# A change to a kernel

A Trainium2 kernel in Tile. Each change is traced through the code before it is run; then its result is given, and at the end why.

## The inputs

From the reference program:

~~~python
D_MODEL = 1024
BATCH = 1
SEQ = 512
DEPTH = 2
CHUNK = 64
N_EVEN = (DEPTH + 1) // 2
N_ODD = DEPTH // 2
EPS = 1e-6
LN_EPS = 1e-5
ROPE_THETA = 10000.0
CONV_DIM = D_MODEL
CONV_WIDTH = 31
RWKV_HEAD = 64
RWKV_HEADS = D_MODEL // RWKV_HEAD
RWKV_DIM = RWKV_HEADS * RWKV_HEAD
LORA_DIM = 64
GN_EPS = 64e-5
ATT_HEADS = 16
ATT_HEAD_DIM = 128
ATT_DIM = ATT_HEADS * ATT_HEAD_DIM
IDX_HEADS = 8
IDX_HEAD_DIM = 64
TOPK_MAX = 256
Q_BLOCK = 128
EVEN_SIZES = (CONV_DIM, CONV_DIM, CONV_DIM,
              RWKV_DIM, RWKV_DIM, RWKV_DIM,
              LORA_DIM, LORA_DIM, RWKV_DIM)
EVEN_COLS = sum(EVEN_SIZES)
EVEN_OUT = CONV_DIM + RWKV_DIM
ODD_SIZES = (ATT_DIM, ATT_HEAD_DIM, ATT_HEAD_DIM,
             IDX_HEADS * IDX_HEAD_DIM, IDX_HEAD_DIM, IDX_HEADS,
             ATT_DIM)
ODD_COLS = sum(ODD_SIZES)
N_MIXERS = 2
N_LRU_LAYERS = (DEPTH + 1) // 2
N_FOX_LAYERS = DEPTH // 2
LRU_WIDTH = 1536
LRU_BLOCKS = 12
LRU_BLOCK_W = LRU_WIDTH // LRU_BLOCKS
CONV_WIDTH_2 = 4
def setup_inputs(seed=0):
    out = dict(first_inputs(seed))
    for name, value in second_inputs(seed + 1).items():
        if name != "x":
            out[name + "_2"] = value
    return out
def setup_inputs(seed=0):
    import zlib
    import numpy as np
    out = dict(_drawn_inputs(seed))
    spreads = {}
    factors = {'rwkv_mu_lora': 3.111, 'rwkv_w_up': 4.76, 'lru_ba_2': 35.212, 'lru_bx_2': 8.0}
    for name, (base, spread) in spreads.items():
        noise = np.random.default_rng([zlib.crc32(name.encode()), seed]).standard_normal(out[name].shape)
        drawn = base * np.exp(spread * noise) if base else spread * noise
        out[name] = __import__('jax').numpy.asarray(drawn.astype(out[name].dtype))
    for name, factor in factors.items():
        out[name] = (out[name] * factor).astype(out[name].dtype)
    return out
~~~

## The kernel

This version passes the check below. Parts that the changes do not touch are left out, as marked.

~~~python
import contextlib
import math
from contextlib import ExitStack
import concourse.bass as bass
import concourse.tile as tile
from concourse import mybir
from concourse._compat import with_exitstack
F = mybir.dt.float32
R = mybir.dt.float32r
B16 = mybir.dt.bfloat16
I32 = mybir.dt.int32
AF = mybir.ActivationFunctionType
OP = mybir.AluOpType
AX = mybir.AxisListType.X
PSUM = bass.MemoryType.PSUM
P = 128
S = 512
D = 1024
ND = D // P
NT = S // P
EPS = 1e-6
LN_EPS = 1e-5
GN_EPS = 64e-5
E05 = math.exp(-0.5)
C = 64
NCH = S // C
# ... lines 27 to 39 left out
def cols(t, n=ND):
    return [t[:, i:i + 1] for i in range(n)]
class Ctx:
    def __init__(self, ctx, tc):
# ... lines 44 to 47 left out
        self.wp = en(tc.tile_pool(name="wp", bufs=1))
        self.keep = en(tc.tile_pool(name="keep", bufs=1))
        self.dram = en(tc.tile_pool(name="dram", bufs=1, space=bass.MemoryType.DRAM))
        self.sb = self.psp = None
        self.slots, self.pslots = {}, {}
        self.ahead = {}
        self.cb = {}
    def name(self, s):
        self.n += 1
        return f"{s}{self.n}"
    @contextlib.contextmanager
    def layer(self, name, ps, **slots):
        self.slots, self.pslots = slots, ps
        with self.tc.tile_pool(name=name, bufs=1) as self.sb:
            with self.tc.tile_pool(name=name + "p", bufs=1, space=PSUM) as self.psp:
                yield
    def t(self, tag="s", shape=(P, S), dt=F, bufs=None):
        n = self.name(tag)
        pool = self.keep if tag in KEEP else self.sb
        return pool.tile(list(shape), dt, name=n, tag=tag, bufs=bufs or KEEP.get(tag) or self.slots[tag])
    def one(self, name, shape, dt=F):
        return self.sb.tile(list(shape), dt, name=self.name(name))
    def ps(self, tag="mm"):
        return self.psp.tile([P, S], F, name=self.name("ps"), tag=tag, bufs=self.pslots[tag])
    def load_consts(self, ins):
        nc, cp = self.nc, self.const
        self.ins = ins
        self.vec = cp.tile([P, NVEC], F, name="vec")
        nc.sync.dma_start(out=self.vec, in_=ins["vec"])
        self.ident = cp.tile([P, P], F, name="ident")
        nc.sync.dma_start(out=self.ident, in_=ins["ident"])
        self.ones = cp.tile([P, P], F, name="ones")
        nc.vector.memset(self.ones, 1.0)
    def load(self, name, shape):
        t = self.one(name, shape)
        self.nc.sync.dma_start(out=t, in_=self.ins[name])
        return t
    def bias(self, v):
        if v not in self.cb:
            t = self.const.tile([P, 1], F, name=self.name("cb"))
            self.nc.vector.memset(t, float(v))
            self.cb[v] = t
        return self.cb[v]
# ... lines 91 to 100 stand in the diff
        if got:
            return got
        nc = self.nc
        raw = self.wp.tile([P, 8, P], F, name=self.name("wr"), tag="wr", bufs=3)
        nc.sync.dma_start(out=raw[:, :kn], in_=self.ins[key][idx][:, k0:k0 + kn])
        h = self.wp.tile([P, 8, P], R, name=self.name("wh"), tag="wh", bufs=2)
        l = self.wp.tile([P, 8, P], R, name=self.name("wl"), tag="wl", bufs=2)
        nc.scalar.copy(h[:, :kn], raw[:, :kn])
        nc.gpsimd.tensor_tensor(out=l[:, :kn], in0=raw[:, :kn], in1=h[:, :kn].bitcast(F), op=OP.subtract)
        return h, l
    def prefetch(self, key, idx, k0=0, kn=8):
        self.ahead[key, idx, k0] = self.wsplit(key, idx, k0, kn)
    def mm3(self, ps, w, x, first=True, last=True):
# ... lines 114 to 120 stand in the diff
        while i < len(ct):
            g = ct[i:i + group]
            group = 1
            i += len(g)
            pss = [self.ps() for _ in g]
            for k0 in range(0, KT, 8):
                kn = min(8, KT - k0)
                w = [self.wsplit(key, (*sub, c), k0, kn) for c in g]
                for k in range(kn):
                    for p, (h, l) in zip(pss, w):
                        self.mm3(p, (h[:, k], l[:, k]), xs[k0 + k], k0 + k == 0, k0 + k == KT - 1)
            for c, p in zip(g, pss):
# ... lines 133 to 139 stand in the diff
                    sl = slice(t * P, (t + 1) * P)
                    for k in range(2):
                        x = [z[:, sl] for z in xs[2 * k2 + k]]
                        self.mm3(pss[t], x, [z[:, k] for z in w], k2 + k == 0, 2 * k2 + k == len(xs) - 1)
            for t in range(NT):
                evac(g, t, pss[t])
    def split(self, src, tag, scale=None):
        nc = self.nc
        h, l = self.t(tag, dt=R), self.t(tag, dt=R)
        self.split_to(src, h, l, scale)
        return h, l
    def split_to(self, src, h, l, scale=None):
        nc = self.nc
        if scale is None:
            nc.scalar.copy(h, src)
            nc.vector.tensor_tensor(out=l, in0=src, in1=h.bitcast(F), op=OP.subtract)
        else:
            nc.scalar.mul(h, src, scale)
            nc.vector.scalar_tensor_tensor(out=l, in0=src, scalar=scale, in1=h.bitcast(F), op0=OP.mult, op1=OP.subtract)
    def bcast_tok(self, r, tag):
        d = self.t("dg", (P, NT, P), bufs=1)
        self.nc.vector.tensor_tensor(out=d, in0=self.ident.unsqueeze(1).to_broadcast([P, NT, P]), in1=r.unsqueeze(2).to_broadcast([P, NT, P]), op=OP.mult)
        p = self.ps(tag)
        self.nc.tensor.matmul(p, lhsT=self.ones, rhs=d.rearrange("p a b -> p (a b)"), start=True, stop=True)
        return p
    def col(self, n=NT):
        return self.t("col", (P, n), bufs=8)
    def normed(self, xT, r, g, shift=None):
        out = []
# ... lines 169 to 182 stand in the diff
    def add(self, x):
        K, nc = self.K, self.K.nc
        sq = K.t(self.tags[0] if self.i in (0, ND - 1) else self.tags[1])
        nc.scalar.activation(sq, x, AF.Square, scale=1.0 if self.g is None else self.g[self.i])
        if self.i == 0:
            self.acc = sq
        elif self.i == ND - 1:
            self.last = sq
# ... lines 191 to 193 left out
    def finish(self, tag):
        K, mm = self.K, self.K.nc.tensor.matmul
        p = K.ps(tag)
        for t in range(NT):
            sl = slice(t * P, (t + 1) * P)
            mm(p[:, t:t + 1], lhsT=self.acc[:, sl], rhs=K.ones[:, 0:1], start=True, stop=False)
            mm(p[:, t:t + 1], lhsT=self.last[:, sl], rhs=K.ones[:, 0:1], start=False, stop=True)
        return p[:, :NT]
def rms_cols(K, s):
    r = K.col()
    K.nc.scalar.activation(r, s, AF.Sqrt, scale=1.0 / D, bias=K.bias(EPS))
# ... lines 205 to 209 left out
    nc.scalar.activation(t, t, AF.Exp, scale=-1.0)
# ... lines 211 to 220 left out
class Ada:
    def __init__(self, K, l):
        self.K, self.l = K, l
# ... lines 224 to 230 stand in the diff
            c = K.cs[:, k:k + 1]
            for o in range(0, w, S):
                s = slice(o, o + S)
                if k == 0:
# ... lines 235 to 249 stand in the diff
    mm = nc.tensor.matmul
    W = "even_w_in"
    VAL, GLU, AG, CR, CKK, CVV, CWA, BG = 0, 8, 16, 24, 32, 40, 48, 49
    v3 = lambda z: z.rearrange("p (c t) -> p c t", t=C)
    p4 = lambda z: z[:, :256].rearrange("p (c t) -> p c t", t=C)
    hs = lambda b: slice(64 * b, 64 * b + 64)
    K.cs = K.const.tile([P, ND], F, name="cs")
# ... lines 257 to 265 stand in the diff
            xT.append(x)
# ... lines 267 to 277 stand in the diff
        up = K.load("rwkv_up", (P, D))
        tiny = K.one("tiny", (P, 72))
        ommu, ka2, ka3, wa2, cb2 = tiny[:, 0:25], tiny[:, 25:33], tiny[:, 33:41], tiny[:, 41:57], tiny[:, 57:65]
# ... lines 281 to 301 left out
        def head_sums(sqs, f):
# ... lines 303 to 309 left out
            for t in range(NT):
                nc.tensor.transpose(p[:8, t * P:(t + 1) * P], r[:, 8 * t:8 * t + 8], K.ident)
            o = K.t("hs", (8, S), bufs=1)
            nc.scalar.copy(o, p[:8])
            return o
        def head_bcast(r8, j):
            p = K.ps("t")
            mm(p, lhsT=ind8[:, j * P:(j + 1) * P], rhs=r8, start=True, stop=True)
            return p
# ... lines 319 to 325 stand in the diff
                    kT[ft] = K.t("k")
                    lerp(p, K.v("rwkv_mu_rkv", 8 + ft), ommu[:, 8 + ft:9 + ft], kT[ft])
                K.project(W, [CKK + f for f in self.fts], hT, ev_k)
                sqs = []
                for ft in self.fts:
                    sq = K.t()
                    nc.scalar.activation(sq, kT[ft], AF.Square, scale=K.v("rwkv_vec", 16 + ft))
                    sqs.append(sq)
# ... lines 334 to 341 left out
                for j, ft in enumerate(self.fts):
                    st = {}
# ... lines 344 to 353 left out
                    L = K.t()
# ... lines 355 to 362 left out
                    kk = L
# ... lines 364 to 367 left out
                    nc.scalar.activation(ak, a, AF.Identity, scale=ka2[:, ft:ft + 1], bias=ka3[:, ft:ft + 1])
                    nc.vector.tensor_tensor(out=ak, in0=kT[ft], in1=ak, op=OP.mult)
                    nc.vector.scalar_tensor_tensor(out=kk, in0=a, scalar=1.0, in1=kk, op0=OP.add, op1=OP.mult)
                    for b in range(2):
                        nc.vector.scalar_tensor_tensor(out=BK[hs(b), j, :, b], in0=v3(kk)[hs(b)], scalar=0.5, in1=v3(iP)[hs(b)], op0=OP.mult, op1=OP.mult)
                        nc.gpsimd.tensor_tensor(out=BK[hs(b), j, :, 1 - b], in0=v3(ak)[hs(b)], in1=v3(iP)[hs(b)], op=OP.mult)
                    nc.vector.scalar_tensor_tensor(out=ak, in0=st["r"], scalar=K.v("rwkv_r_k", ft), in1=ak, op0=OP.mult, op1=OP.mult)
                    p = K.ps("t")
# ... lines 376 to 384 stand in the diff
                        for b in range(2):
# ... lines 386 to 404 stand in the diff
                nc.vector.tensor_copy(Yu[:, 0:1, 1:2], Nu[:, 0:1, 1:2])
                for t in range(2, 32):
# ... lines 407 to 437 stand in the diff
                for b in range(2):
                    p = K.ps("t")
                    for j in range(4):
                        mm(p[:, j * P:(j + 1) * P], lhsT=BK[hs(b), j, c].rearrange("p a t -> p (a t)"), rhs=AR[hs(b), j, c], start=True, stop=True)
                    nc.vector.tensor_tensor(out=G[:, :, b], in0=p.rearrange("p (u t) -> p u t", t=P), in1=gmask.unsqueeze(1).to_broadcast([P, 4, P]), op=OP.mult)
                p = K.ps("t")
                for j in range(4):
                    nc.tensor.transpose(p[:, j * P:(j + 1) * P], BK[:, j, c].rearrange("p a t -> p (a t)"), K.ident)
                BKt = K.t("BKt", (P, 8, C))
                nc.scalar.copy(BKt, v3(p))
                SAV = K.t("SAV", (P, 2, 4, C))
# ... lines 449 to 455 left out
                for j in range(4):
                    for b in range(2):
                        mm(pu[hs(b), j * C:(j + 1) * C], lhsT=G[hs(1 - b), j, b, 0:C], rhs=SAV[hs(1 - b), b, j], start=True, stop=True)
                U = K.t("U", (P, 4, C))
                nc.scalar.copy(U, p4(pu))
                if ST is not None:
                    pu = K.ps("u")
                    for j in range(4):
                        for b in range(2):
                            mm(pu[hs(b), j * C:(j + 1) * C], lhsT=AR[hs(b), j, c, 0], rhs=ST[hs(b), j], start=True, stop=True)
                    nc.vector.tensor_tensor(out=U, in0=p4(pu), in1=U, op=OP.add)
# ... lines 467 to 473 stand in the diff
                    pc = K.ps("u")
                    for j in range(4):
                        for b in range(2):
                            mm(pc[hs(b), j * C:(j + 1) * C], lhsT=BKt[:, 2 * j + b], rhs=SAV[:, b, j], start=True, stop=True)
                    new = K.t("ST", (P, 4, C))
                    pcb = self.PC[:, :, c].unsqueeze(2).to_broadcast([P, 4, C])
                    if ST is None:
                        nc.vector.tensor_tensor(out=new, in0=p4(pc), in1=pcb, op=OP.mult)
                    else:
                        nc.vector.tensor_tensor(out=new, in0=p4(pc), in1=ST, op=OP.add)
                        nc.vector.tensor_tensor(out=new, in0=new, in1=pcb, op=OP.mult)
                    self.ST = new
                py = K.ps("u")
                for j in range(4):
                    for b in range(2):
# ... lines 489 to 496 stand in the diff
                    p = K.ps("t")
                    mm(p, lhsT=bcenter, rhs=self.AR[:, j, :, 0], start=True, stop=True)
                    y, sq = K.t("k"), K.t()
                    nc.scalar.copy(y, p)
                    nc.scalar.activation(sq, p, AF.Square)
                    yc.append(y)
                    sqs.append(sq)
                def f_gn(r, p):
                    nc.scalar.activation(r, p, AF.Sqrt, scale=1.0 / 64, bias=K.bias(GN_EPS))
                    nc.vector.reciprocal(r, r)
                r8 = head_sums(sqs, f_gn)
                out = []
                for j, ft in enumerate(self.fts):
# ... lines 510 to 522 stand in the diff
            st = {}
            def ev_g(c, p):
                st["g"] = K.t("fg")
                nc.scalar.activation(st["g"], p, AF.Tanh, scale=0.5)
            def ev_v(c, p):
# ... lines 528 to 589 stand in the diff
            x = K.t("x")
# ... lines 591 to 597 stand in the diff
            y = K.t()
            nc.sync.dma_start(out=y, in_=d)
            ys.append(K.split(y, "h"))
        ss = SumSq(K, tags=("k", "v"))
        def ev_o2(c, p):
            ev_o(c, p)
            ss.add(xT[c])
# ... lines 605 to 644 left out
def rope(K, p, cos, sin, half, rows=P):
    nc = K.nc
    s, t = K.t(), K.t()
    for i in range(0, rows, half):
        j = i ^ half
        nc.scalar.copy(s[i:i + half], p[j:j + half])
    nc.vector.tensor_tensor(out=t[:rows], in0=p[:rows], in1=cos[:rows], op=OP.mult)
    nc.gpsimd.tensor_tensor(out=s[:rows], in0=s[:rows], in1=sin[:rows], op=OP.mult)
    nc.vector.tensor_tensor(out=t[:rows], in0=t[:rows], in1=s[:rows], op=OP.add)
    return t
def dsa_layer(K, xT, rcol, tabs, A):
    nc = K.nc
    mm = nc.tensor.matmul
    H = 16
# ... lines 659 to 665 stand in the diff
    ki, qi = {}, []
    def ev_ki(c, p):
        t = rope(K, p, cosI, sinI, 32, 64)
        h, l = ki["x"] = K.t("ki", dt=R), K.t("ki", dt=R)
        K.split_to(t[:64], h[:64], l[:64])
# ... lines 671 to 673 left out
        nc.scalar.mul(ws[64:72], p[64:72], 8 ** -0.5)
        pt = K.ps("t")
        for t in range(NT):
            nc.tensor.transpose(pt[:, 8 * t:8 * t + 8], ws[64:72, t * P:(t + 1) * P], K.ident[64:72, 64:72])
        ki["w"] = K.one("wi", (P, 32))
        nc.vector.tensor_copy(ki["w"], pt[:, :32])
    def ev_qi(c, p):
        qi.append(K.split(rope(K, p, cosI, sinI, 32), "pT"))
    K.project(W, [CKI, CQI], hT, lambda c, p: (ev_ki if c == CKI else ev_qi)(c, p), group=2)
    K.project(W, [CQI + i for i in range(1, 4)], hT, ev_qi)
    ci = K.t(dt=I32)
    nc.vector.tensor_copy(ci, pf)
    nc.vector.tensor_single_scalar(ci, ci, 6, op=OP.arith_shift_right)
    cid = pf
    nc.vector.tensor_copy(cid, ci)
    pt = K.ps("t")
    for t in range(NT):
        nc.tensor.transpose(pt[:, t * P:(t + 1) * P], cid[:, t * P:(t + 1) * P], K.ident)
    cq = K.one("cq", (P, NT))
    nc.vector.tensor_copy(cq, pt[:, 0:S:P])
    bias = []
    def select(t):
        qs = slice(t * P, t * P + P)
        adm, acc = K.t("adm"), K.t("acc")
        nc.vector.tensor_scalar(out=adm, in0=cid, scalar1=cq[:, t:t + 1], scalar2=None, op0=OP.is_le)
        nc.vector.tensor_scalar(out=acc, in0=adm, scalar1=1.0, scalar2=-NEG, op0=OP.subtract, op1=OP.mult)
        for h in range(8):
            r = slice(64 * (h % 2), 64 * (h % 2) + 64)
            p = K.ps("lg")
            K.mm3(p, [z[r, qs] for z in qi[h // 2]], [z[r] for z in ki["x"]])
            rl = K.t("rl")
# ... lines 705 to 717 left out
    def ev_v(c, p):
        f = K.t()
        nc.scalar.copy(f, p)
        pt = K.ps("t")
# ... lines 722 to 730 left out
    K.project(W, [CK], hT, ev_k)
    K.project(W, [CV], hT, ev_v)
    K.project(W, [0, 1], hT, ev_q)
    for t in range(1, NT):
        select(t)
        K.project(W, list(range(2 + 5 * (t - 1), min(H, 2 + 5 * t))), hT, ev_q)
    vh, vl = kv["v"]
    SC = 128 ** -0.5
# ... lines 739 to 747 stand in the diff
            mx, sm = K.t("st", (P, 1)), K.t("st", (P, 1))
            nc.vector.tensor_tensor_reduce(out=pp, in0=lg, in1=bias[t], scale=1.0, scalar=-3e38, op0=OP.add, op1=OP.max, accum_out=mx)
            nc.vector.tensor_scalar(out=mx, in0=mx, scalar1=-SC, scalar2=None, op0=OP.mult)
            nc.scalar.activation(pp, pp, AF.Exp, scale=SC, bias=mx, accum_out=sm)
            nc.vector.reciprocal(sm, sm)
            nc.gpsimd.tensor_scalar(out=pp, in0=pp, scalar1=sm, scalar2=None, op0=OP.mult)
# ... lines 754 to 765 stand in the diff
            nc.vector.scalar_tensor_tensor(out=g, in0=g, scalar=1.0, in1=p, op0=OP.add, op1=OP.mult)
            nc.vector.tensor_tensor(out=g, in0=po, in1=g, op=OP.mult)
            og.append(g)
        K.project(W, [CG + hd], hT, ev_g)
# ... lines 770 to 776 stand in the diff
    r1 = rms_cols(K, s1.finish("t"))
    m = K.col()
    nc.vector.tensor_tensor(out=m, in0=s2.finish("t"), in1=r1, op=OP.mult)
    nc.vector.tensor_tensor(out=m, in0=m, in1=r1, op=OP.mult)
    rr = K.const.tile([P, 2, NT], F, name="rr")
# ... lines 782 to 784 left out
def lru_layer(K, xT, rr):
    nc = K.nc
    NB = 12
    rp = K.bcast_tok(rr[:, 0], "t")
    for i, x in enumerate(xT):
        nc.vector.scalar_tensor_tensor(out=x, in0=x, scalar=K.v("final_g", i), in1=rp, op0=OP.mult, op1=OP.mult)
    rp = K.bcast_tok(rr[:, 1], "t")
    hT = K.normed(xT, rp, [K.v("norm_g_2", i) for i in range(ND)])
# ... lines 793 to 798 left out
    sp, sn = t[4], t[5]
# ... lines 800 to 804 left out
    ys = []
    for n0 in range(0, NB, 4):
        blk = []
        for n in range(n0, n0 + 4):
# ... lines 809 to 818 left out
            xs = K.split(xc, "xs")
# ... lines 820 to 838 left out
            def ev_g(c, p):
                g = K.t("g")
                blk.append((n, r, i, m, u, g))
                st = nc.scalar.activation(g, p, AF.Tanh, scale=0.5)
# ... lines 843 to 860 left out
def fox_layer(K, xT, rcol, out):
    nc = K.nc
    mm = nc.tensor.matmul
    rp = K.bcast_tok(rcol, "t")
    hT = K.normed(xT, rp, [K.v("norm_g_2", ND + i) for i in range(ND)])
# ... lines 866 to 871 left out
    V = [tuple(K.t("V", (P, D), R) for _ in range(2)) for _ in range(NT)]
# ... lines 873 to 891 left out
    pt = K.ps("t")
# ... lines 893 to 900 left out
    ys = []
    for pr in range(8):
        st = {}
        def ev(c, p):
            st["q" if c < 8 else "k"] = K.split(p, "qk", 0.125 if c < 8 else 1.0)
        K.project("fox_w_qkg", [pr, 8 + pr], hT, ev)
        po = [K.ps("po") for _ in range(2)]
        for b in range(2):
            hd = 2 * pr + b
# ... lines 910 to 917 stand in the diff
                lg = K.ps("lg")
                K.mm3(lg[:, :nn], [z[r, qs] for z in st["q"]], [z[r, :nn] for z in st["k"]], True, False)
                mm(lg[:, qs], lhsT=identb, rhs=maskb, start=False, stop=True)
                pp = K.t("pp")
                mx, sm = K.t("st", (P, 1)), K.t("st", (P, 1))
                nc.vector.tensor_tensor_reduce(out=pp[:, :n], in0=lg[:, :n], in1=nb[:, :n], scale=1.0, scalar=-3e38, op0=OP.add, op1=OP.max, accum_out=mx)
                nc.vector.tensor_scalar(out=mx, in0=mx, scalar1=-1.0, scalar2=None, op0=OP.mult)
                nc.scalar.activation(pp[:, :n], pp[:, :n], AF.Exp, bias=mx, accum_out=sm)
                nc.vector.reciprocal(sm, sm)
                nc.gpsimd.tensor_scalar(out=pp[:, :n], in0=pp[:, :n], scalar1=sm, scalar2=None, op0=OP.mult)
# ... lines 928 to 940 stand in the diff
            nc.vector.scalar_tensor_tensor(out=g, in0=g, scalar=1.0, in1=p, op0=OP.add, op1=OP.mult)
            for b in range(2):
                r = slice(64 * b, 64 * b + 64)
                nc.vector.tensor_tensor(out=g[r], in0=po[b][r], in1=g[r], op=OP.mult)
            ys.append(g)
        K.project("fox_w_qkg", [16 + pr], hT, ev_g)
    gb = K.one("gb", (P, D))
    nc.sync.dma_start(out=gb, in_=K.ins["final_g_2"].to_broadcast([P, D]))
# ... lines 949 to 958 left out
    def ev_o(g, t, p):
        xs = xtok[t][:, g * S:(g + 1) * S]
        nc.vector.tensor_tensor(out=xs, in0=xs, in1=p, op=OP.add)
        sq = K.t("s")
        nc.scalar.activation(sq, xs, AF.Square, accum_out=ss[:, t, g:g + 1])
        if g == 1:
# ... lines 965 to 968 left out
            for q in range(2):
                c = slice(q * S, q * S + S)
                nc.vector.scalar_tensor_tensor(out=xtok[t][:, c], in0=xtok[t][:, c], scalar=r, in1=gb[:, c], op0=OP.mult, op1=OP.mult)
            nc.sync.dma_start(out=out[t * P:(t + 1) * P], in_=xtok[t])
    K.project_tok("fox_w_out", [K.split(y, "h", 0.5) for y in ys], ev_o)
@with_exitstack
def tile_blocks(ctx, tc, ins, out):
    K = Ctx(ctx, tc)
# ... lines 977 to 987 stand in the diff
    return w.reshape(k // P, P, n // P, P).transpose(2, 1, 0, 3)
def _wm(w):
    return w.reshape(4, 2, P, 2, S).transpose(3, 0, 2, 1, 4).reshape(2, 4, P, 8, P)
# ... lines 991 to 1032 left out
def kernel(**inputs):
# ... lines 1034 to 1037 left out
    ins = {k[3:]: nc.dram_tensor(k, v.shape, mybir.dt.from_np(v.dtype), kind="ExternalInput").ap() for k, v in arrays.items()}
# ... lines 1039 to 1043 left out
~~~

## The check

Each version is built for the chip and then run in the instruction-level simulator with its race detector on. The run must end, and the outputs must be finite and agree with the reference within bounds. A version can fail by a data race, a semaphore race, a deadlock, NaN or inf, wrong values, a read of memory that it has not written, or a refusal by the build. The simulator fills memory that was never written with NaN and refuses most reads of bytes that still belong to an earlier tile. Tile gives a tile its slot at its first write; tiles of one tag take their slots in the order in which the code first writes them, while other ready work may be reordered; a deadlock over slots is found when the kernel is built.

## Change 1, to the kernel above

~~~diff
--- before.py
+++ after.py
@@ -91,10 +91,10 @@
     def v(self, name, i=0, n=1):
         o = VCOL[name] + i
         return self.vec[:, o:o + n]
-    def spill(self, t):
+    def spill(self, t, eng=None):
         n = self.name("sp")
         d = self.dram.tile(list(t.shape), F, name=n, tag=n)
-        self.nc.sync.dma_start(out=d, in_=t)
+        (eng or self.nc.sync).dma_start(out=d, in_=t)
         return d
     def wsplit(self, key, idx, k0, kn):
         got = self.ahead.pop((key, idx, k0), None)
@@ -114,7 +114,7 @@
         mm = self.nc.tensor.matmul
         mm(ps, lhsT=w[0], rhs=x[0], start=first, stop=False)
         mm(ps, lhsT=w[0], rhs=x[1], start=False, stop=False)
-        mm(ps, lhsT=w[1], rhs=x[0], start=False, stop=last)
+        self.last_mm = mm(ps, lhsT=w[1], rhs=x[0], start=False, stop=last).ins
     def project(self, key, ct, xs, evac, group=1, sub=()):
         KT = len(xs)
         i = 0
@@ -133,7 +133,7 @@
                 evac(c, p)
     def project_tok(self, key, xs, evac):
         for g in range(2):
-            pss = [self.ps() for _ in range(NT)]
+            pss = [self.ps(tag) for tag in ("mm", "mm", "lg", "lg")]
             for k2 in range(len(xs) // 2):
                 w = [z.rearrange("p (k a) c -> p k (a c)", k=2) for z in self.wsplit(key, (g, k2), 0, 8)]
                 for t in range(NT):
@@ -169,14 +169,13 @@
         for i, x in enumerate(xT):
             f = self.t("f")
             self.nc.vector.scalar_tensor_tensor(out=f, in0=x, scalar=g[i], in1=r, op0=OP.mult, op1=OP.mult)
-            if shift is None:
-                out.append(self.split(f, "h"))
-            else:
-                h, l = self.t("h", dt=R), self.t("h", dt=R)
-                self.nc.scalar.activation(h, f, AF.Identity, bias=shift[i])
-                self.nc.vector.scalar_tensor_tensor(out=l, in0=f, scalar=shift[i], in1=h.bitcast(F), op0=OP.add, op1=OP.subtract)
-                out.append((h, l))
+            out.append(self.split(f, "h") if shift is None else self.shifted(f, shift[i]))
         return out
+    def shifted(self, f, shift):
+        h, l = self.t("h", dt=R), self.t("h", dt=R)
+        self.nc.scalar.activation(h, f, AF.Identity, bias=shift)
+        self.nc.vector.scalar_tensor_tensor(out=l, in0=f, scalar=shift, in1=h.bitcast(F), op0=OP.add, op1=OP.subtract)
+        return h, l
 class SumSq:
     def __init__(self, K, g=None, tags=("sqa", "sq")):
         self.K, self.g, self.tags, self.i = K, g, tags, 0
@@ -224,7 +223,7 @@
         self.m = K.const.tile([P, 24], F, name=K.name("mod"))
     def part(self, j, n, tag, pstag):
         K, nc, w = self.K, self.K.nc, n * P
-        acc = K.t(tag + "a", (P, w))
+        acc = K.t("awa", (P, w))
         for k in range(ND):
             raw = K.t(tag, (P, w))
             nc.sync.dma_start(out=raw, in_=K.ins["ada_w"][self.l, k * P:(k + 1) * P, j * P:j * P + w])
@@ -235,15 +234,16 @@
                     nc.vector.tensor_scalar(out=acc[:, s], in0=raw[:, s], scalar1=c, scalar2=None, op0=OP.mult)
                 else:
                     nc.vector.scalar_tensor_tensor(out=acc[:, s], in0=raw[:, s], scalar=c, in1=acc[:, s], op0=OP.mult, op1=OP.add)
-        p = K.ps(pstag)
-        for i in range(n):
-            nc.tensor.matmul(p[:, i:i + 1], lhsT=acc[:, i * P:(i + 1) * P], rhs=K.ones[:, 0:1], start=True, stop=True)
-        nc.vector.tensor_tensor(out=self.m[:, j:j + n], in0=p[:, :n], in1=K.v("ada_b", 24 * self.l + j, n), op=OP.add)
-    def done(self):
+        def rest():
+            p = K.ps(pstag)
+            for i in range(n):
+                nc.tensor.matmul(p[:, i:i + 1], lhsT=acc[:, i * P:(i + 1) * P], rhs=K.ones[:, 0:1], start=True, stop=True)
+            nc.vector.tensor_tensor(out=self.m[:, j:j + n], in0=p[:, :n], in1=K.v("ada_b", 24 * self.l + j, n), op=OP.add)
+        return rest
+    def scale(self):
         K = self.K
         self.g1 = K.const.tile([P, ND], F, name=K.name("g1"))
         K.nc.vector.scalar_tensor_tensor(out=self.g1, in0=self.m[:, 8:16], scalar=1.0, in1=K.v("norm_g", ND * self.l, ND), op0=OP.add, op1=OP.mult)
-        self.shift, self.gate = self.m[:, 0:8], self.m[:, 16:24]
 def even_layer(K, ada1):
     nc = K.nc
     ins = K.ins
@@ -257,9 +257,9 @@
     nc.scalar.activation(K.cs, K.v("c", 0, ND), AF.Silu)
     A = Ada(K, 0)
     xT = []
-    with K.layer("ada0", {"u": 2, "t": 2}, aw=6, awa=2, f=2, sqa=2, sq=2, xs=8):
+    with K.layer("ada0", {"u": 2, "t": 2}, aw=6, awa=2, f=8, sqa=2, sq=2, xs=8):
         ss = SumSq(K)
-        A.part(8, 8, "aw", "u")
+        A.part(8, 8, "aw", "u")()
         for i in range(ND):
             x = K.t("xs")
             nc.sync.dma_start(out=x, in_=ins["xT"][:, i])
@@ -267,11 +267,17 @@
             ss.add(x)
         for c in (CWA, CKK):
             K.prefetch(W, (c,))
-        A.part(0, 8, "aw", "u")
-        A.done()
+        A.scale()
         rp = K.bcast_tok(rms_cols(K, ss.finish("t")), "t")
-        hT = K.normed(xT, rp, cols(A.g1), cols(A.shift))
-    with K.layer("even", {"mm": 3, "t": 3, "u": 2}, s=6, k=4, v=4, q4=3, no=1, Yt=4, BKt=2, SAV=2, U=2, ST=2, cu=2, fg=2, aw=2, awa=1):
+        fs = []
+        for i, x in enumerate(xT):
+            f = K.t("f")
+            nc.vector.scalar_tensor_tensor(out=f, in0=x, scalar=A.g1[:, i:i + 1], in1=rp, op0=OP.mult, op1=OP.mult)
+            fs.append(f)
+        for j in (0, 4):
+            A.part(j, 4, "aw", "u")()
+        hT = [K.shifted(f, A.m[:, i:i + 1]) for i, f in enumerate(fs)]
+    with K.layer("even", {"mm": 3, "t": 3, "u": 2}, s=6, k=4, v=4, q4=3, no=1, Yt=1, BKt=2, SAV=2, U=2, ST=2, cu=2, fg=2, mean=2, awa=1):
         ka = K.v("rwkv_vec", 24, 8)
         bones, bcenter, gmask = K.load("bones", (P, P)), K.load("bcenter", (P, P)), K.load("gmask", (P, P))
         cmask, ind2, ind8 = K.load("cmask", (P, S)), K.load("ind2", (P, 2)), K.load("ind8", (8, 4 * P))
@@ -319,7 +325,7 @@
         class Half:
             def __init__(self, hf):
                 self.hf, self.fts = hf, range(4 * hf, 4 * hf + 4)
-            def prep(self):
+            def prep(self, between):
                 kT, self.vT, self.bon = {}, {}, {}
                 def ev_k(c, p):
                     ft = c - CKK
@@ -376,9 +382,12 @@
                     mm(p, lhsT=bones, rhs=ak, start=True, stop=True)
                     nc.vector.tensor_tensor(out=a, in0=p, in1=self.vT[j], op=OP.mult)
                     self.bon[j] = K.spill(a)
+                    between(j)
             def inverse(self):
                 AR, BK = self.AR, self.BK
-                Nt, Yt, X11 = {}, {}, {}
+                No, Nu = K.t("no", (P, 4 * NCH, 32)), K.t("q4", (P, 32, 32))
+                n = K.name("sp")
+                nd = K.dram.tile([P, 4 * NCH, C], F, name=n, tag=n)
                 for j in range(4):
                     p = K.ps("t")
                     for c in range(NCH):
@@ -386,19 +395,12 @@
                             mm(p[hs(b), c * C:(c + 1) * C], lhsT=BK[hs(b), j, c, b], rhs=AR[hs(b), j, c, 0], start=True, stop=True)
                     n = K.t(shape=(P, NCH, C))
                     nc.vector.tensor_tensor(out=n, in0=v3(p), in1=gmask[:, None, 0:C].to_broadcast([P, NCH, C]), op=OP.mult)
-                    nd = K.spill(n)
-                    if j == 0:
-                        No = K.t("no", (P, 4, NCH, 32))
-                        Nu = K.t("q4", (P, 32, 32))
-                    Nt[j] = No[:, j]
-                    for b in range(2):
-                        r = 64 * b
-                        nc.sync.dma_start(out=No[r:r + 32, j], in_=nd[r:r + 32, :, 32:64])
-                    for b in range(2):
-                        for q in range(2):
-                            o = 64 * q + 16 * j + 8 * b
-                            r = 64 * b + 32 * q
-                            nc.sync.dma_start(out=Nu[o:o + 8], in_=nd[r:r + 32, :, 32 * q:32 * q + 32].rearrange("a c b -> c a b"))
+                    nc.sync.dma_start(out=nd[:, NCH * j:NCH * j + NCH], in_=n)
+                quarters = [(b, q, 64 * b + 32 * q, slice(64 * q + 32 * b, 64 * q + 32 * b + 32)) for b in range(2) for q in range(2)]
+                for b, q, r, o in quarters:
+                    nc.sync.dma_start(out=Nu[o], in_=nd[r:r + 32, :, 32 * q:32 * q + 32].rearrange("a u b -> u a b"))
+                    if q == 0:
+                        nc.sync.dma_start(out=No[r:r + 32], in_=nd[r:r + 32, :, 32:64])
                 Yu, pr = K.t("q4", (P, 32, 32)), K.t("q4", (P, 32, 32))
                 nc.gpsimd.memset(Yu, 0.0)
                 nc.gpsimd.memset(Yu.rearrange("p a b -> p (a b)")[:, 0::33], 1.0)
@@ -407,31 +409,30 @@
                     nb = Nu[:, 0:t, t].unsqueeze(1).to_broadcast([P, t, t])
                     nc.vector.tensor_tensor(out=pr[:, 0:t, 0:t], in0=Yu[:, 0:t, 0:t], in1=nb, op=OP.mult)
                     nc.vector.tensor_reduce(out=Yu[:, 0:t, t], in_=pr[:, 0:t, 0:t], op=OP.add, axis=AX)
-                nc.vector.tensor_copy(pr[0:64], Yu[0:64].rearrange("p a b -> p b a"))
-                Yd, Xd = K.spill(Yu), K.spill(pr[0:64])
-                x4 = K.t("q4", (P, 4, NCH, 32))
-                for j in range(4):
-                    y, x = K.t("Yt", (P, NCH, C)), x4[:, j]
-                    Yt[j], X11[j] = y, x
-                    for b in range(2):
-                        r = 64 * b
-                        o = 16 * j + 8 * b
-                        nc.gpsimd.memset(y[r + 32:r + 64, :, 0:32], 0.0)
-                        nc.sync.dma_start(out=y[r:r + 32, :, 0:32], in_=Yd[o:o + 8].rearrange("c a b -> a c b"))
-                        nc.sync.dma_start(out=y[r + 32:r + 64, :, 32:64], in_=Yd[64 + o:64 + o + 8].rearrange("c a b -> a c b"))
-                        nc.sync.dma_start(out=x[r:r + 32], in_=Xd[o:o + 8].rearrange("c a b -> a c b"))
+                Yd = K.spill(Yu)
+                self.last = nc.vector.tensor_copy(pr[0:64], Yu[0:64].rearrange("p a b -> p b a"))
+                Xd = K.spill(pr[0:64])
+                Yt = self.Yt = K.t("Yt", (P, 4 * NCH, C))
+                X11 = K.t("q4", (P, 4 * NCH, 32))
+                for b, q, r, o in quarters:
+                    f = lambda d, o: d[o].rearrange("u a b -> a u b")
+                    nc.sync.dma_start(out=Yt[r:r + 32, :, 32 * q:32 * q + 32], in_=f(Yd, o))
+                    if q == 0:
+                        nc.sync.dma_start(out=X11[r:r + 32], in_=f(Xd, o))
+                    else:
+                        nc.gpsimd.memset(Yt[r:r + 32, :, 0:32], 0.0)
                 for j in range(4):
                     p, p2 = K.ps("t"), K.ps("t")
                     o1 = K.t("o1", (P, NCH, 32), bufs=1)
                     for b in range(2):
                         r, r2 = slice(64 * b, 64 * b + 32), slice(64 * b + 32, 64 * b + 64)
                         for c in range(NCH):
-                            mm(p[r2, 32 * c:32 * c + 32], lhsT=Nt[j][r, c], rhs=X11[j][r, c], start=True, stop=True)
+                            mm(p[r2, 32 * c:32 * c + 32], lhsT=No[r, NCH * j + c], rhs=X11[r, NCH * j + c], start=True, stop=True)
                         nc.scalar.copy(o1[r2], p[r2, :256].rearrange("p (c t) -> p c t", t=32))
                         for c in range(NCH):
-                            mm(p2[r, 32 * c:32 * c + 32], lhsT=o1[r2, c], rhs=Yt[j][r2, c, 32:64], start=True, stop=True)
-                        nc.scalar.copy(Yt[j][r, :, 32:64], p2[r, :256].rearrange("p (c t) -> p c t", t=32))
-                self.Yt, self.ST = Yt, None
+                            mm(p2[r, 32 * c:32 * c + 32], lhsT=o1[r2, c], rhs=Yt[r2, NCH * j + c, 32:64], start=True, stop=True)
+                        nc.scalar.copy(Yt[r, NCH * j:NCH * j + NCH, 32:64], p2[r, :256].rearrange("p (c t) -> p c t", t=32))
+                self.ST = None
             def chunk(self, c):
                 AR, BK, ST = self.AR, self.BK, self.ST
                 G = K.t("q4", (P, 4, 2, P))
@@ -467,7 +468,7 @@
                 ps = K.ps("u")
                 for j in range(4):
                     for b in range(2):
-                        mm(ps[hs(b), j * C:(j + 1) * C], lhsT=self.Yt[j][hs(b), c], rhs=U[hs(b), j], start=True, stop=True)
+                        mm(ps[hs(b), j * C:(j + 1) * C], lhsT=self.Yt[hs(b), NCH * j + c], rhs=U[hs(b), j], start=True, stop=True)
                 nc.scalar.copy(SAV[0:64, 0], p4(ps)[0:64])
                 nc.vector.tensor_copy(SAV[64:128, 1], p4(ps)[64:128])
                 if c < NCH - 1:
@@ -489,8 +490,9 @@
                         o = py[hs(b), j * C:(j + 1) * C]
                         if ST is not None:
                             mm(o, lhsT=ST[hs(b), j], rhs=AR[hs(b), j, c, 1], start=True, stop=False)
-                        mm(o, lhsT=SAV[:, b, j], rhs=G[:, j, b, C:], start=ST is None, stop=True)
+                        last = mm(o, lhsT=SAV[:, b, j], rhs=G[:, j, b, C:], start=ST is None, stop=True)
                 nc.scalar.copy(AR[:, :, c, 0], p4(py))
+                return last.ins
             def finish(self, gate):
                 sqs, yc = [], []
                 for j in range(4):
@@ -510,13 +512,13 @@
                     p = head_bcast(r8, j)
                     y, bt, g = yc[j], K.t(), K.t()
                     nc.sync.dma_start(out=bt, in_=self.bon[j])
-                    nc.sync.dma_start(out=g, in_=gate[ft])
+                    nc.sync.dma_start(out=g, in_=gate[BG + ft])
                     nc.vector.scalar_tensor_tensor(out=y, in0=y, scalar=K.v("rwkv_vec", 32 + ft), in1=p, op0=OP.mult, op1=OP.mult)
                     nc.vector.scalar_tensor_tensor(out=y, in0=y, scalar=K.v("rwkv_vec", 40 + ft), in1=bt, op0=OP.add, op1=OP.add)
                     nc.vector.tensor_tensor(out=y, in0=y, in1=g, op=OP.mult)
                     out.append(K.spill(y))
                 return out
-        cv, bg = {}, {}
+        cv, gates = {}, {}
         def conv_in(ft):
             u = K.t("cu", (P, S + 30))
             nc.gpsimd.memset(u[:, 0:30], 0.0)
@@ -528,62 +530,84 @@
                 nc.vector.scalar_tensor_tensor(out=u[:, 30:], in0=st["g"], scalar=1.0, in1=p, op0=OP.add, op1=OP.mult)
             K.project(W, [GLU + ft], hT, ev_g)
             K.project(W, [VAL + ft], hT, ev_v)
-            acc = K.t("x")
+            cv[ft] = u
+        def taps(ft):
+            u, acc = cv[ft], K.t("x")
             nc.vector.tensor_scalar(out=acc, in0=u[:, 0:S], scalar1=K.v("conv_w", ft), scalar2=cb2[:, ft:ft + 1], op0=OP.mult, op1=OP.add)
             for q in range(1, 31):
                 nc.vector.scalar_tensor_tensor(out=acc, in0=u[:, q:q + S], scalar=K.v("conv_w", 8 * q + ft), in1=acc, op0=OP.mult, op1=OP.add)
             cv[ft] = acc
-        def ev_b(c, p):
+        def ev_gate(c, p):
             g = K.t("fg")
             nc.scalar.activation(g, p, AF.Silu)
-            bg[c - BG] = K.spill(g)
+            gates[c] = K.spill(g, nc.scalar)
+        def conv_stats():
+            acc = K.t("mean")
+            nc.gpsimd.tensor_tensor(out=acc, in0=cv[0], in1=cv[1], op=OP.add)
+            for i in range(2, ND):
+                nc.gpsimd.tensor_tensor(out=acc, in0=acc, in1=cv[i], op=OP.add)
+            K.project(W, [AG + f for f in range(3)], hT, ev_gate)
+            p = K.ps("mm")
+            with K.tc.issue_after(K.last_mm):
+                mm(p, lhsT=K.ones, rhs=acc, start=True, stop=True)
+            mean = K.t("mean")
+            nc.scalar.mul(mean, p, 1.0 / D)
+            for i in range(ND):
+                nc.gpsimd.tensor_tensor(out=cv[i], in0=cv[i], in1=mean, op=OP.subtract)
+                sq = K.t("cu") if i else K.t("mean")
+                nc.scalar.activation(sq[:, :S], cv[i], AF.Square)
+                if i == 0:
+                    acc = sq
+                else:
+                    nc.gpsimd.tensor_tensor(out=acc, in0=acc, in1=sq[:, :S], op=OP.add)
+            K.project(W, [AG + f for f in range(3, 8)], hT, ev_gate)
+            p = K.ps("mm")
+            with K.tc.issue_after(K.last_mm):
+                mm(p, lhsT=K.ones, rhs=acc, start=True, stop=True)
+            nc.scalar.activation(mean, p, AF.Sqrt, scale=1.0 / D, bias=K.bias(4 * LN_EPS))
+            return mean
+        def norm_conv(r):
+            nc.vector.reciprocal(r, r)
+            for i in range(ND):
+                y, g = cv[i], K.t("cu")[:, :S]
+                nc.sync.dma_start(out=g, in_=gates[AG + i])
+                nc.vector.scalar_tensor_tensor(out=y, in0=y, scalar=K.v("conv_vec", 8 + i), in1=r, op0=OP.mult, op1=OP.mult)
+                nc.scalar.activation(y, y, AF.Silu, bias=K.v("conv_vec", 16 + i))
+                nc.vector.tensor_tensor(out=y, in0=y, in1=g, op=OP.mult)
         yb = []
         H0, H1 = Half(0), Half(1)
-        H0.prep()
+        conv_in(0)
+        taps(0)
+        at = {0: lambda: conv_in(1), 1: lambda: taps(1), 2: lambda: conv_in(2), 3: lambda: taps(2)}
+        H0.prep(lambda j: at[j]())
         H0.inverse()
-        for ft in range(4):
-            conv_in(ft)
+        K.project(W, [BG + f for f in range(8)], hT, ev_gate)
         for c in range(NCH):
             H0.chunk(c)
-        for ft in range(4, 8):
-            conv_in(ft)
-        K.project(W, [BG + f for f in range(4)], hT, ev_b)
-        yb += H0.finish(bg)
-        H1.prep()
+        with K.tc.issue_after(H0.last.ins):
+            for ft in range(3, 6):
+                conv_in(ft)
+                taps(ft)
+        yb += H0.finish(gates)
+        conv_in(6)
+        taps(6)
+        at = {0: lambda: conv_in(7), 1: lambda: taps(7)}
+        H1.prep(lambda j: at.get(j, lambda: None)())
         H1.inverse()
-        K.project(W, [BG + f for f in range(4, 8)], hT, ev_b)
+        r = conv_stats()
+        with K.tc.issue_after(H1.last.ins):
+            norm_conv(r)
+        parts = [(A, 16), (A, 20), (ada1, 8), (ada1, 12), (ada1, 16), (ada1, 20), (ada1, 0), (ada1, 4)]
+        rest = None
         for c in range(NCH):
             H1.chunk(c)
-        p = K.ps("t")
-        for i in range(ND):
-            mm(p, lhsT=K.ones, rhs=cv[i], start=i == 0, stop=i == ND - 1)
-        mean = K.t("fg")
-        nc.scalar.mul(mean, p, 1.0 / D)
-        p = K.ps("t")
-        for i in range(ND):
-            nc.vector.tensor_tensor(out=cv[i], in0=cv[i], in1=mean, op=OP.subtract)
-            sq = K.t("cu")
-            nc.scalar.activation(sq, cv[i], AF.Square)
-            mm(p, lhsT=K.ones, rhs=sq, start=i == 0, stop=i == ND - 1)
-        r = K.t("fg")
-        nc.scalar.activation(r, p, AF.Sqrt, scale=1.0 / D, bias=K.bias(4 * LN_EPS))
-        nc.vector.reciprocal(r, r)
-        ya = []
-        for i in range(ND):
-            y = cv[i]
-            nc.vector.scalar_tensor_tensor(out=y, in0=y, scalar=K.v("conv_vec", 8 + i), in1=r, op0=OP.mult, op1=OP.mult)
-            nc.scalar.activation(y, y, AF.Silu, bias=K.v("conv_vec", 16 + i))
-            def ev_a(c, p):
-                g = K.t("cu")
-                nc.scalar.activation(g[:, :S], p, AF.Silu)
-                nc.vector.tensor_tensor(out=y, in0=y, in1=g[:, :S], op=OP.mult)
-            K.project(W, [AG + i], hT, ev_a)
-        for part in (16, 20, 8, 12, 0, 4):
-            ada1.part(part, 4, "aw", "t")
-        ada1.done()
-        for part in (16, 20):
-            A.part(part, 4, "aw", "t")
-        yb += H1.finish(bg)
+            if rest:
+                rest()
+            a, j = parts[c]
+            rest = a.part(j, 4, "k", "t")
+        rest()
+        ada1.scale()
+        yb += H1.finish(gates)
         ya = [K.split(cv[i], "h") for i in range(ND)]
         xT = []
         for i in range(ND):
@@ -591,7 +615,7 @@
             nc.sync.dma_start(out=x, in_=ins["xT"][:, i])
             xT.append(x)
         def ev_o(c, p):
-            nc.vector.scalar_tensor_tensor(out=xT[c], in0=p, scalar=A.gate[:, c:c + 1], in1=xT[c], op0=OP.mult, op1=OP.add)
+            nc.vector.scalar_tensor_tensor(out=xT[c], in0=p, scalar=A.m[:, 16 + c:17 + c], in1=xT[c], op0=OP.mult, op1=OP.add)
         K.project("even_w_out", list(range(ND)), ya, ev_o, sub=(0,))
         ys = []
         for d in yb:
@@ -659,7 +683,7 @@
     W = "odd_w_in"
     CK, CV, CQI, CKI, CG = 16, 17, 18, 22, 23
     rp = K.bcast_tok(rcol, "t")
-    hT = K.normed(xT, rp, cols(A.g1), cols(A.shift))
+    hT = K.normed(xT, rp, cols(A.g1), cols(A.m))
     pf, cosA, sinA, cosI, sinI = (K.one("tab", (P, S)) for _ in range(5))
     for t, d in zip((pf, cosA, sinA, cosI, sinI), tabs):
         nc.sync.dma_start(out=t, in_=d)
@@ -739,9 +763,11 @@
     og = []
     for hd in range(H):
         qx = K.split(rope(K, qraw[hd], cosA, sinA, 64), "qs")
-        pT = [(K.t("pT", dt=R), K.t("pT", dt=R)) for _ in range(NT)]
+        pT = []
         for t in range(NT):
             qs = slice(t * P, t * P + P)
+            if t % 2 == 0:
+                pT.append([K.t("pT", (P, NT, 2 * P), R) for _ in range(2)])
             lg = K.ps("lg")
             K.mm3(lg, [z[:, qs] for z in qx], kv["k"])
             pp = K.t("pp")
@@ -754,12 +780,13 @@
             pt = K.ps("t")
             for j in range(NT):
                 nc.tensor.transpose(pt[:, j * P:(j + 1) * P], pp[:, j * P:(j + 1) * P], K.ident)
+            o = t % 2 * P
+            K.split_to(pt.rearrange("p (j q) -> p j q", q=P), *[z[:, :, o:o + P] for z in pT[-1]])
+        po = K.ps("po")
+        for i in range(2):
             for j in range(NT):
-                K.split_to(pt[:, j * P:(j + 1) * P], pT[j][0][:, qs], pT[j][1][:, qs])
-        po = K.ps("po")
-        for j in range(NT):
-            js = slice(j * P, j * P + P)
-            K.mm3(po, (vh[:, js], vl[:, js]), pT[j], j == 0, j == NT - 1)
+                js = slice(j * P, j * P + P)
+                K.mm3(po[:, 2 * P * i:2 * P * (i + 1)], (vh[:, js], vl[:, js]), [z[:, j] for z in pT[i]], j == 0, j == NT - 1)
         def ev_g(c, p):
             g = K.t("q")
             nc.scalar.activation(g, p, AF.Tanh, scale=0.5)
@@ -770,7 +797,7 @@
     ys = [K.split(g, "h" if i < 8 else "pT" if i < 14 else "kk", 0.5) for i, g in enumerate(og)]
     s1, s2 = SumSq(K, None, ("bias", "pp")), SumSq(K, cols(K.v("final_g", 0, ND)), ("bias", "pp"))
     def ev_o(c, p):
-        nc.vector.scalar_tensor_tensor(out=xT[c], in0=p, scalar=A.gate[:, c:c + 1], in1=xT[c], op0=OP.mult, op1=OP.add)
+        nc.vector.scalar_tensor_tensor(out=xT[c], in0=p, scalar=A.m[:, 16 + c:17 + c], in1=xT[c], op0=OP.mult, op1=OP.add)
         s1.add(xT[c])
         s2.add(xT[c])
     K.project("odd_w_out", list(range(ND)), ys, ev_o)
@@ -910,8 +937,12 @@
             r = slice(64 * b, 64 * b + 64)
             nb = K.t("nb")
             nc.sync.dma_start(out=nb, in_=nckd[hd:hd + 1].to_broadcast([P, S]))
-            pT = [(K.t("pT", dt=R), K.t("pT", dt=R)) for _ in range(NT)]
+            pT = []
             for qb in range(NT):
+                if qb % 2 == 0:
+                    pT.append([K.t("pT", (P, NT, 2 * P), R) for _ in range(2)])
+                    for z in pT[-1]:
+                        nc.scalar.mul(z[:, qb + 1, 0:P], K.ident, 0.0)
                 n = (qb + 1) * P
                 nn = max(n, 256)
                 qs = slice(qb * P, qb * P + P)
@@ -928,13 +959,11 @@
                 pt = K.ps("t")
                 for j in range(qb + 1):
                     nc.tensor.transpose(pt[:, j * P:(j + 1) * P], pp[:, j * P:(j + 1) * P], K.ident)
-                for j in range(qb + 1):
-                    K.split_to(pt[:, j * P:(j + 1) * P], pT[j][0][:, qs], pT[j][1][:, qs])
-            for z in pT[3]:
-                nc.gpsimd.tensor_scalar(out=z[:, 2 * P:3 * P], in0=K.ident, scalar1=0.0, scalar2=None, op0=OP.mult)
-            for j in range(NT):
-                n0 = min(j, 2) * P
-                K.mm3(po[b][:, n0:], [z[:, pr * P:pr * P + P] for z in V[j]], [z[:, n0:] for z in pT[j]], j == 0, j == NT - 1)
+                o = qb % 2 * P
+                K.split_to(pt[:, :n].rearrange("p (j q) -> p j q", q=P), *[z[:, :qb + 1, o:o + P] for z in pT[-1]])
+            for i in range(2):
+                for j in range(2 * i + 2):
+                    K.mm3(po[b][:, 2 * P * i:2 * P * (i + 1)], [z[:, pr * P:pr * P + P] for z in V[j]], [z[:, j] for z in pT[i]], j == 0, j == 2 * i + 1)
         def ev_g(c, p):
             g = K.t("y")
             nc.scalar.activation(g, p, AF.Tanh, scale=0.5)
@@ -977,11 +1006,11 @@
     K.load_consts(ins)
     ada1 = Ada(K, 1)
     xT, rcol, tabs = even_layer(K, ada1)
-    with K.layer("dsa", {"mm": 2, "lg": 3, "t": 2, "po": 1}, f=1, s=4, ki=2, kk=4, qs=3, pT=12, q=17, adm=1, acc=2, rl=2, bias=4, pp=4, st=16):
+    with K.layer("dsa", {"mm": 2, "lg": 3, "t": 2, "po": 1}, f=1, s=4, ki=2, kk=4, qs=3, pT=6, q=17, adm=1, acc=2, rl=2, bias=4, pp=4, st=16):
         rr = dsa_layer(K, xT, rcol, tabs, ada1)
     with K.layer("lru", {"mm": 3, "t": 4}, f=2, xc=3, xp=2, xs=4, wax=2, wah=2, wal=2, ri=9, u=5, m=5, g=5, y=24):
         rcol = lru_layer(K, xT, rr)
-    with K.layer("fox", {"mm": 4, "lg": 1, "t": 1, "po": 2}, f=2, s=3, V=8, qk=6, nb=2, pT=12, pp=4, st=16, y=8):
+    with K.layer("fox", {"mm": 2, "lg": 2, "t": 2, "po": 2}, f=2, s=3, V=8, qk=6, nb=2, pT=6, pp=4, st=16, y=8):
         fox_layer(K, xT, rcol, out)
 def _wt(w):
     k, n = w.shape
~~~

### Trace

1. Hunks in order.
- `spill` gains `eng`. `mm3` records `last_mm`. `project_tok` takes PSUM tags mm, mm, lg, lg. `shifted` is factored out of `normed`.
- `Ada.part` uses tag `awa` and returns `rest`. `done` becomes `scale`.
- `ada0` has f=8, with shift parts 0 and 4. `even` has Yt=1, mean=2 and no `aw`.
- `prep` takes `between`. `inverse` uses whole-half tiles `No`, `Nu`, `Yt`, `X11` and DRAM tile `nd`. `chunk` indexes `8*j+c`.
- The conv is split into `conv_in`, `taps`, `conv_stats`, `norm_conv`. Gates are spilled, and ada parts run between chunks on tag `k`.
- dsa: `pT` tiles become (P,4,256), and bufs go from 12 to 6. fox: the same, with PSUM 2/2/2/2.

2. `part` and `rest`. In `ada0`, `A.part(8, 8, ...)()` fills m[:,8:16] before `A.scale()` reads them. Parts 0 and 4, each w=512 with one pass over `o`, fill m[:,0:8] before `shifted` reads them. In H1, trip c=0 starts (A,16), trip 1 runs its `rest` and then starts (A,20), and trip 7 starts (ada1,4), which the final `rest()` closes. `awa` has one slot, and its reader is written before the next `acc`. ada1 columns 8:24 and 0:8 are all filled before `scale` and dsa. Closes.

3. Do eight `f` tiles fit in `ada0`? Listed tags: aw 6x4 KiB, awa 2x4, f 8x2, sqa and sq 8, xs 16, totalling 72 KiB. Growth is 12 KiB in a layer whose other pools are shared. In `even`, two `aw` slots of 2 KiB leave and two `mean` slots of 2 KiB arrive. Closes with no net growth there.

4. Prefetch against the new `conv_in(0)`. CWA and CKK are prefetched into `wh` and `wl`, two slots each, and CKK is consumed only in `H0.prep`. Can GLU 0 and VAL 0 both proceed? CWA's consumer is in left-out lines. Once it is released, GLU 0 takes that slot, and VAL 0 takes it again after GLU 0's matmuls, because slots come from a free pool rather than fixed rotation. One free slot suffices, so the suspicion is not borne out.

5. `inverse` indexing. `nd[:, NCH*j:NCH*j+NCH]` gives u=8j+c, for j=0 u 0..7 and for j=3 u 24..31, covering all 32. Quarters: b=0,q=0 has r=0, o=0:32; b=0,q=1 has r=32, o=64:96; b=1,q=0 has r=64, o=32:64; b=1,q=1 has r=96, o=96:128. `Nu[o]` receives (u,a,b) as 32x32x32, covering 128 partitions. `Xd` holds 64 partitions and is read only with q=0, so o lies within 0:64. `Yt` rows r with q=1 get zeros in 0:32 and data in 32:64. Rows with q=0 get data in 0:32, and `scalar.copy` fills 32:64 for each j before `chunk`. `No` is read only on rows 0:32 and 64:96, which q=0 writes. `q4` holds Nu, Yu, pr, and X11 then takes Nu's slot. Addresses agree.

6. Completion of the spills: `nd`, `Yd` and `Xd` are DRAM tiles, written whole and then read by other DMAs. The Trainium skill's page on DMA says a dependent DMA must wait for the first one's completion semaphore. Here the framework tracks tile accesses and emits that wait. The gate spills on the scalar queue are tiles too. Closed by the tile dependency.

7. `mean` slots in `conv_stats`: acc is #1, mean #2, and sq for i=0 is #3 in #1's slot after the first ones-matmul. #2 lives until `norm_conv`. `cu` alternates between two slots for i=1..7, each read by Square's consumer on gpsimd. All these operands are SBUF for gpsimd, with no PSUM. `issue_after(K.last_mm)` and `issue_after(H0.last.ins)` point to earlier instructions, so these edges alone make no cycle. Gate keys 16..23 and 49..56 do not collide.

8. fox. PSUM tags 2+2+2+2 are eight banks. `project_tok` takes two mm and two lg, and evacuates them before the next g. For pT, i=0 holds j=0,1 and the zeroed part is `z[:, 1, 0:P]`; i=1 holds j=0..3 and the zeroed part is `z[:, 3, 0:P]`. qb=0 writes j=0 in columns 0:128, qb=1 writes j=0,1 in 128:256, so i=0 is fully written for j=0,1. qb=2 writes j=0..2 and qb=3 writes j=0..3, so i=1 is also full. Four tiles live per head fit six slots.

9. dsa, attention loop. t=0 and t=2 each append two tiles; both halves of all four j are written by t and t+1. `K.mm3(po[:, 0:256], ...)` then 256:512, each a group that ends before the next starts, in disjoint columns. The second group's start clears the bank's bits but not data, as the Trainium skill's PSUM page states, and the first group is finished. Four tiles in use fit six.

10. Other users of tag `pT` in dsa. Is six enough for them? `ev_qi` does `qi.append(K.split(rope(...), "pT"))`. It runs for CQI and for CQI+1..3, four splits of two tiles: eight live tiles. `split` calls `self.t(tag, dt=R)`, and `t` takes bufs from `self.slots["pT"]`, now 6. A (P,S) tile occupies one slot even though the slot grew to 4 KiB. `pT` sits in the layer's slots, while tags in KEEP come from the other pool, so 6 is the count.

11. Can the seventh tile (qi[3] high part) get a slot? A release of qi[0] needs all its readers: `select(t)` for t=1,2,3 reads `qi[h // 2]` for h=0..7. In `select(1)`, h=6 needs qi[3] to write its `lg` PSUM tile. `select(2)` and `select(3)` write later `lg` tiles, and tiles of one tag are first written in code order. So qi[0] is held until select(3), select(3) stands behind select(1)'s h=6, and that stands behind qi[3], which waits for a slot of qi[0..2]. All six slots are held by qi[0..2]. The cycle is closed.

12. A second place: `ys` uses `"pT" if i < 14` for i=8..13, six splits or 12 live tiles. Each output column of `odd_w_out` accumulates over all 16 `ys`, and every tile is read by c=7. The seventh pT tile (i=11) cannot wait for ys[8], because c=0 already needs ys[11]. The old count of 12 matches this need exactly; 6 does not. Doubling the bytes per slot does not supply slots.

13. Weighing: the conv reorder, `inverse` layout, ada deferral and fox changes close. The `pT=6` count fails on every schedule, first at qi[3] in dsa and again at `ys`. The forecast is a slot deadlock, found while the kernel is being built.

Verdict before the run: it deadlocks (chance of passing: 3 in 100).

### Result

The version deadlocked.

~~~text
DeadlockException: Deadlock detected!
Tile pT1153_6445 (needed by I-6447, InstTensorCopy from kernel.py::154) is waiting for a slot of tag 'pT' of pool 'dsa' (bufs=6); all of that tag's slots are held by pT1129_6313, pT1130_6314, pT1137_6357, pT1138_6358, pT1145_6401, pT1146_6402.
Tile adm1204_6706 (needed by I-6708, InstTensorScalarPtr from kernel.py::722) is waiting for a slot of tag 'adm' of pool 'dsa' (bufs=1); all of that tag's slots are held by adm1158_6460.
Tile qs1371_7615 (needed by I-7617, InstTensorTensor from kernel.py::155) is waiting for a slot of tag 'qs' of pool 'dsa' (bufs=3); all of that tag's slots are held by qs1336_7463, qs1337_7464, qs1370_7614.
Tile s1437_7910 (needed by I-7913, InstTensorTensor from kernel.py::675) is waiting for a slot of tag 's' of pool 'dsa' (bufs=4); all of that tag's slots are held by s1152_6437, s1369_7608, s1403_7759, s1436_7909.
Tile q1503_8207 (needed by I-8208, InstActivation from kernel.py::792) is waiting for a slot of tag 'q' of pool 'dsa' (bufs=17); all of that tag's slots are held by q1233_6866, q1238_6899, q1243_6932, q1248_6965, q1273_7094, q1278_7127, q1283_7160, q1288_7193, q1293_7226, q1318_7355, q1323_7388, q1328_7421, q1333_7454, q1367_7603, q1401_7754, q1435_7905, q1469_8056.
Tile ps1567_8478 (needed by I-8485, InstMatmult from kernel.py::115) is waiting for a slot of tag 'mm' of pool 'dsap' (bufs=2); all of that tag's slots are held by ps1499_8176, ps1533_8327.
Tile wh1637_8783 (needed by I-8785, InstTensorCopy from kernel.py::108) is waiting for a slot of tag 'wh' of pool 'wp' (bufs=2); all of that tag's slots are held by wh1569_8481, wh1603_8632.
Tile wr1738_9234 (needed by I-9235, InstDMACopy from kernel.py::105) is waiting for a slot of tag 'wr' of pool 'wp' (bufs=3); all of that tag's slots are held by wr1636_8781, wr1670_8932, wr1704_9083.
If the tiles on a line above must be live at the same time, raise bufs= for their tag or give some of them another tag.
[cut]
~~~

## Trying a fix

Steps 10 and 11 found it. pT1153_6445 is the seventh (P, S) tile; the six holders, pT1129_6313 to pT1146_6402, are qi[0..2] under bufs=6. The 4 KiB slots supply the bytes, so `split` can pack both parts into one; this also cures step 12's `ys`.

~~~diff
--- before.py
+++ after.py
@@ -146,5 +146,9 @@
     def split(self, src, tag, scale=None):
         nc = self.nc
-        h, l = self.t(tag, dt=R), self.t(tag, dt=R)
+        if tag == "pT":
+            z = self.t(tag, (P, 2, S), R)
+            h, l = z[:, 0], z[:, 1]
+        else:
+            h, l = self.t(tag, dt=R), self.t(tag, dt=R)
         self.split_to(src, h, l, scale)
         return h, l
~~~

The four `qi` splits now take four slots and the six in `ys` take six, exactly bufs=6. Head 0 can use two free slots and waits for the rest only on earlier `select` readers. Slots stay at 4 KiB, so the pool does not grow. Indexing and bitcasting the views match uses elsewhere. The remaining risk is a second fault in dsa, lru or fox that the deadlock hid; a pass is likely. Chance of passing: 87 in 100.

The patched version passed the check.

The pass confirms that six `pT` slots of 4 KiB are enough once each split takes one, for `qi` and for `ys`, in the simulator; the patched version was not run on a chip. The patch cures the fault and keeps the whole change. It gives up the separate release of a split's two parts, which now share a slot. The two callers, `ev_qi` and the `ys` list, could be mended instead; no run tested either use alone.

## Why change 1 failed

Tiles of one tag share its `bufs` slots, and a slot holds one tile at a time however small the tile is. The message shows it: under `bufs=6` it names six (P, S) tiles as the holders of all the slots, although each fills only half of a 4 KiB slot. Before the change `pT=12` covered the largest demand, the twelve tiles of `ys`, and left room for the eight of `qi`. The larger attention tiles kept the bytes but halved the slots.

On a chip. The build stops while the instructions are being ordered, so no program exists and nothing reaches a chip.

The trace in hindsight. The forecast was right, and steps 10 and 11 decided it.

Step 11 is probably incomplete in one detail: it lists the readers of `qi[0]` as "`select(t)` for t=1,2,3". The slot of `adm` is held by a tile numbered just after the tiles for `ci`, `pt` and `cq`, which puts a `select` call before the projections of `CK` and `CV`. It is likely `select(0)`, called in left-out lines, which is then the first to wait for `qi[3]`. What step 11 says of `select(1)` and `select(3)` still holds, and the cycle is of the same kind.

Step 12's second shortage recounts correctly, but no run reached it; the patched version removes it together with the first. Step 4 rested on a left-out consumer of CWA. The patched version passed with the `even` and fox code as the change left it, which bears out the slot and PSUM counts of steps 4, 7 and 8.

To carry over. When a change cuts a tag's `bufs` because one user now packs its data into fewer, larger tiles, list every other user of that tag and count its live tiles, since a larger slot still holds only one tile.
